# A change to a kernel

A Trainium2 kernel in raw Bass for eight cores. Each change is traced through the code before it is run; then its result is given, and at the end why.

## The inputs

From the reference program:

~~~python
D_MODEL = 1024
BATCH = 1
SEQ = 128
DEPTH = 1
DEC_BATCH = 1
DEC_SEQ = 2048
PAST_LEN = 256
GRID_W = 64
CHUNK = 128
D_A = 1024
H_A = 4
DH_A = D_A // H_A
D_B = 1024
G_B = 4
DG_B = D_B // G_B
N_IF = 2 * 2 * H_A
N_IN = 5 * D_A + N_IF + 3 * D_B + 2 * D_MODEL
EPS = 1e-6
kernel_name = "hybrid_mlstm_gmlp_diffusion_step"
_drawn_inputs = setup_inputs
def setup_inputs(seed: int = 0) -> dict:
    key = jax.random.key(seed)
    ks = jax.random.split(key, 20)
    nrm = lambda k, shape, s: jax.random.normal(k, shape, jnp.float32) * s
    f_bias = jnp.linspace(3.0, 6.0, H_A, dtype=jnp.float32)
    b_if = jnp.stack([nrm(ks[9], (DEPTH, 2, H_A), 0.1),
                      f_bias + nrm(ks[10], (DEPTH, 2, H_A), 0.1)], axis=2)
    return {
        "x_prompt": nrm(ks[0], (BATCH, SEQ, D_MODEL), 1.0),
        "x_sample": nrm(ks[1], (DEC_BATCH, DEC_SEQ, D_MODEL), 1.0),
        "c": nrm(ks[2], (DEC_BATCH, D_MODEL), 1.0),
        "state_C": nrm(ks[3], (DEC_BATCH, DEPTH, 2, H_A, DH_A, DH_A), 0.5),
        "state_n": nrm(ks[4], (DEC_BATCH, DEPTH, 2, H_A, DH_A), 0.5),
        "state_m": nrm(ks[5], (DEC_BATCH, DEPTH, 2, H_A), 1.0),
        "c_ctx": nrm(ks[6], (D_MODEL,), 1.0),
        "norm_g": 1.0 + nrm(ks[7], (DEPTH, D_MODEL), 0.02),
        "w_ada": nrm(ks[8], (DEPTH, D_MODEL, 3 * D_MODEL), 0.5 * D_MODEL ** -0.5),
        "b_ada": nrm(ks[11], (DEPTH, 3 * D_MODEL), 0.02),
        "w_in": nrm(ks[12], (DEPTH, D_MODEL, N_IN), D_MODEL ** -0.5),
        "b_if": b_if,
        "g_sgu": 1.0 + nrm(ks[13], (DEPTH, D_B), 0.02),
        "w_s": nrm(ks[14], (DEPTH, G_B, CHUNK, CHUNK), CHUNK ** -0.5),
        "b_s": 1.0 + nrm(ks[15], (DEPTH, G_B, CHUNK), 0.1),
        "w_proj_a": nrm(ks[16], (DEPTH, D_A, D_MODEL), D_A ** -0.5),
        "w_proj_b": nrm(ks[17], (DEPTH, D_B, D_MODEL), D_B ** -0.5),
        "w_out": nrm(ks[18], (DEPTH, D_MODEL, D_MODEL), D_MODEL ** -0.5),
        "norm_f": 1.0 + nrm(ks[19], (D_MODEL,), 0.02),
    }
def setup_inputs(seed=0):
    import zlib
    import numpy as np
    out = dict(_drawn_inputs(seed))
    spreads = {}
    factors = {'state_C': 8.0,
     'state_n': 4.378,
     'state_m': 6.591,
     'g_sgu': 8.0,
     'b_s': 4.942,
     'norm_f': 2.84}
    for name, (base, spread) in spreads.items():
        noise = np.random.default_rng([zlib.crc32(name.encode()), seed]).standard_normal(out[name].shape)
        drawn = base * np.exp(spread * noise) if base else spread * noise
        out[name] = __import__('jax').numpy.asarray(drawn.astype(out[name].dtype))
    for name, factor in factors.items():
        out[name] = (out[name] * factor).astype(out[name].dtype)
    return out
~~~

## The kernel

This version passes the check below. Parts that the changes do not touch are left out, as marked.

~~~python
from contextlib import ExitStack
import numpy as np
import concourse.bass as bass
from concourse import mybir
F32 = mybir.dt.float32
F32R = mybir.dt.float32r
ALU = mybir.AluOpType
ACT = mybir.ActivationFunctionType
AX = mybir.AxisListType
CORES = 8
P = 128
D = 1024
KT = D // P
H = 4
DH = D // H
DV = DH + 2
DE = DH + 1
HT = DH // P
N_IF = 4 * H
# ... lines 20 to 22 left out
CTXO = P // CORES
TOK = CTXO + OWN
# ... lines 25 to 28 left out
PAIRS = KT // 2
PER_PAIR = 4
MOD_UNITS = PAIRS * PER_PAIR
# ... lines 32 to 41 left out
class Step:
    def __init__(self, kind, j, g, units, i):
        self.kind, self.j, self.g, self.units, self.i, self.p = kind, j, g, units, i, i % 2
def make_steps():
    steps, unit = [], 0
# ... lines 47 to 57 stand in the diff
            steps.append(Step(kind, j, g, units, len(steps)))
    return steps, unit
STEPS, UNITS = make_steps()
FIRST = {}
# ... lines 62 to 64 left out
LATE = FIRST["vb"]
# ... lines 66 to 75 left out
def spills_before(slot, n):
    return sum(m < n and at == slot for m, (_, at) in SPILL.items())
# ... lines 78 to 94 stand in the diff
                  ("rolemask", 2 * REM * H), ("cmask", 2 * CTXO), ("cupto", 2 * CTXO), ("pair_if", N_IF), ("b_if", N_IF), ("m0", 2 * H),
                  ("g_sgu", KT), ("norm_f", KT)):
    CONST[_name] = (_at, _at + _n)
# ... lines 98 to 100 left out
def build(nc):
    def given(name, shape):
        return nc.dram_tensor(name, shape, F32, kind="ExternalInput").ap()
    def result(name, shape):
# ... lines 105 to 110 stand in the diff
    x_rem = given("x_rem", [REM, P, KT, P])
    c_cols = given("c_cols", [P, KT, 2])
    consts = given("consts", [P, N_CONST])
# ... lines 114 to 117 left out
    ws_ctx = given("ws_ctx", [P, H, CTXO])
    state0 = given("state0", [H, P, 2, HT, DE])
    y_out = result("y_out", [P, KT, TOK])
# ... lines 121 to 126 stand in the diff
        return top.enter_context(nc.semaphore(name))
    def sb(stack, name, shape, dt=F32):
        return stack.enter_context(nc.sbuf_tensor(name, shape, dt))
    with top:
        def same_place(stack, *tensors):
            made = []
            for name, shape, dt in tensors[:-1]:
                with nc.sbuf_tensor(name, shape, dt) as t:
                    made.append(t)
            return made + [sb(stack, *tensors[-1])]
        def raw_and_part(stack, name, shape):
            return same_place(stack, (name + "_raw", shape, F32), (name, shape, F32R))
        cst = sb(top, "cst", [P, N_CONST])
        hown_raw, hown = zip(*(raw_and_part(top, f"hown{r}", [P, KT, HO]) for r in range(2)))
        whi = sb(top, "whi", [P, RING - 1, UNIT], F32R)
# ... lines 142 to 151 stand in the diff
        neghalf = sb(top, "neghalf", [P, 1])
        with nc.sbuf_tensor("if_rows", [2 * N_IF, 4 * P], F32) as if_rows:
# ... lines 154 to 167 left out
        ident, ones, pair_if, sum_parts = (const(n) for n in ("ident", "ones", "pair_if", "sum_parts"))
# ... lines 169 to 172 left out
        b_ada, norm_g, g_sgu, norm_f = (const(n) for n in ("b_ada", "norm_g", "g_sgu", "norm_f"))
# ... lines 174 to 177 left out
        with ExitStack() as st:
# ... lines 179 to 181 left out
            rdiag0 = sb(st, "rdiag0", [P, TOK])
# ... lines 183 to 190 left out
        with ExitStack() as st:
            rdiag = sb(st, "rdiag", [P, 2, 2 * P])
            csil = sb(st, "csil", [P, KT, 32])
# ... lines 194 to 206 left out
        late = ExitStack()
        NK = OWN + P
        kT = sb(late, "kT", [P, KT, NK])
        vN = sb(late, "vN", [P, OWNC + 1, H, DE])
        qT = sb(late, "qT", [P, KT, TOK])
        Sh = [sb(late, f"Sh{s}", [P, 2, HT, DE]) for s in range(2)]
        gateA, yahi = raw_and_part(late, "yahi", [P, KT, TOK])
        yT, uz, yblo = same_place(late, ("yT", [P, KT, TOK], F32), ("uz", [P, KT, TOK], F32), ("yblo", [P, KT, TOK], F32R))
        mg_sum, mglo = raw_and_part(late, "mglo", [P, KT, TOK])
        ga_ring = [sb(late, f"ga_ring{s}", [P, 2, TOK]) for s in range(2)]
        haT, yalo = raw_and_part(late, "yalo", [P, KT, TOK])
# ... lines 218 to 224 stand in the diff
        Gb = sb(late, "Gb", [P, 2, OWN])
        sc = sb(late, "sc", [P, 2, OWN])
        pr = sb(late, "pr", [P, 2, 3 * P])
# ... lines 228 to 234 stand in the diff
        cA = sb(late, "cA", [P, 2 * H, CTXO])
        cgm = sb(late, "cgm", [P, 1])
        cdiag = sb(late, "cdiag", [P, P])
# ... lines 238 to 241 left out
        cden = sb(late, "cden", [P, 2 * H, CTXO])
        cps = sb(late, "cps", [P, H, CTXO])
        yacc = sb(late, "yacc", [P, 2, TOK])
        zrow = sb(late, "zrow", [H, OWN])
# ... lines 246 to 251 stand in the diff
        side2 = top.enter_context(nc.psum_tensor("side2", [P, 512], F32))
# ... lines 253 to 266 stand in the diff
            sem(n) for n in ("sq_done", "tree_step", "tree_done", "ss_done", "ms_done", "pow_done", "diag_done", "bcast_done", "xhat_done",
                             "h32_done", "hhi_done", "h_ready", "half_made"))
        first_sq, first_tree, pair32, pair_hi, pair_ready = (sem(n) for n in ("first_sq", "first_tree", "pair32", "pair_hi", "pair_ready"))
        stage_act, stage_dve, rows_full, rows_copied, gates_done = (
            sem(n) for n in ("stage_act", "stage_dve", "rows_full", "rows_copied", "gates_done"))
        spilled = [sem(f"spilled{s}") for s in range(3)]
        chain, dve_step = sem("chain"), sem("dve_step")
        kv_done, kv_hi, kv_lo, own_done = sem("kv_done"), sem("kv_hi"), sem("kv_lo"), sem("own_done")
        s_loaded, s_init, s_made = [sem(f"s_loaded{s}") for s in range(2)], sem("s_init"), sem("s_made")
        s_stored = [sem(f"s_stored{s}") for s in range(2)]
        kT_made, v_made, vb_made = sem("kT_made"), sem("v_made"), sem("vb_made")
        late_loaded = {n: sem(f"late_{n}") for n in ("small", "q", "o", "u", "gb", "xown")}
        ga_loaded = [sem(f"ga_loaded{s}") for s in range(2)]
        sh_loaded = [sem(f"sh_loaded{s}") for s in range(2)]
        z_sig, pb_made = sem("z_sig"), sem("pb_made")
        vss_done, vms_done, vpow_done, ws_scaled = sem("vss_done"), sem("vms_done"), sem("vpow_done"), sem("ws_scaled")
        g_made, sc_made, arg_made, e_made, p_made, qs_made, hn_made, cm_made, cg_made = (
            sem(n) for n in ("g_made", "sc_made", "arg_made", "e_made", "p_made", "qs_made", "hn_made", "cm_made", "cg_made"))
        em_arg, em_made, cem_arg, cem_made, carg_made, ce_made, cp_made, cps_made = (
            sem(n) for n in ("em_arg", "em_made", "cem_arg", "cem_made", "carg_made", "ce_made", "cp_made", "cps_made"))
        kec_made, cst_copied, m_stored = sem("kec_made"), sem("cst_copied"), sem("m_stored")
        cst_stored = sem("cst_stored")
        yb32, yb_hi, yb_made, ya32, ya_hi, ya_made, mg32, mg_hi, mg_made = (
            sem(n) for n in ("yb32", "yb_hi", "yb_made", "ya32", "ya_hi", "ya_made", "mg32", "mg_hi", "mg_made"))
# ... lines 291 to 294 left out
        def w_part(r, n):
            if SLOT[n] == RING - 1:
                return (whi_end, wlo_end)[r][:, :]
            return (whi, wlo)[r][:, SLOT[n], :]
        def w_mod_at(m):
            return mod_a[:, m, :] if m < MOD_LATE else mod_b[:, m - MOD_LATE, :]
# ... lines 301 to 314 left out
        def roots(u):
            at = 2 * (u % 2) if u else 4
# ... lines 317 to 322 left out
        STEP_OF = [0, 1] + [3 + (u - 2) * 9 // 4 for u in range(2, NU)]
# ... lines 324 to 330 left out
        for n, (first, last) in enumerate(MODULATED):
            at = STEP_OF[last] + 3
# ... lines 333 to 340 left out
        GROUPED = [(0, 3, 1)] + [(3 + at, min(4, REM - at), 1 + min(at + 4, REM)) for at in range(0, REM, 4)]
# ... lines 342 to 357 left out
        def block_done(eng, s):
            if s.kind == "kv" and s.g < GROUPS - 1:
                eng.wait_ge(kv_done, s.j * (GROUPS - 1) + s.g + 1)
            else:
                eng.wait_ge(w_used, s.units[-1] + 1)
        def block_read(s):
# ... lines 364 to 371 stand in the diff
        def chunk_number(s, c):
            return (s.j * GROUPS + s.g) * 2 + c
        with nc.Block() as block:
            @block.sync
            def _(sp):
                def load(n):
                    if BEFORE[n] is not None:
                        sp.wait_ge(w_used, BEFORE[n] + 1)
# ... lines 380 to 386 stand in the diff
                    if s.kind not in OUT_TO:
                        return
                    to, slot = SPILL[s.i - FIRST["q"]]
                    sp.wait_ge(*block_read(s))
                    sp.dma_start(own_d[to][:, 2 * s.j:2 * s.j + 2, :], stage[slot]).then_inc(spilled[slot], 16)
                sp.dma_start(cT[:, :, :], c_cols).then_inc(c_loaded, 16)
                sp.dma_start(x0, x_own).then_inc(x_loaded[0], 16)
                sp.dma_start(cst[:, 0:N_FIRST], consts[:, 0:N_FIRST]).then_inc(const_loaded, 16)
                load_mod(0)
                load_mod(1)
                sp.dma_start(wif, w_if).then_inc(wif_loaded, 16)
# ... lines 398 to 402 left out
                sp.dma_start(x1, x_ctx).then_inc(x_loaded[1], 16)
                load(3)
                sp.dma_start(cst[:, N_FIRST:], consts[:, N_FIRST:]).then_inc(more_const_loaded, 16)
# ... lines 406 to 409 left out
                sp.wait_ge(m_used, MOD_UNITS)
# ... lines 411 to 416 left out
                    for u, k in X_AT[i]:
                        load_x(u, k)
# ... lines 419 to 424 stand in the diff
                sp.wait_ge(y_stored, 16 * KT // 2)
            @block.gpsimd
            def _(pool):
# ... lines 428 to 430 left out
                nc.gpsimd.memset(csil[:, :, :], 0.0).then_inc(c_zero, 1)
# ... lines 432 to 448 left out
                def power(u):
                    pool.wait_ge(ms_done, u + 1)
                    if u:
                        nc.gpsimd.tensor_tensor(roots(u), roots(u), neghalf[:, 0:1].broadcast_to([P, len(token_tiles(u))]), ALU.pow).then_inc(pow_done, 1)
                        return
                    for t, (lo, hi) in enumerate(token_tiles(u)):
# ... lines 455 to 460 stand in the diff
                    power(u)
                def load_state(h):
                    if h < 2:
                        pool.wait_ge(chain, 20)
                        pool.wait_ge(w_used, KV_UNITS)
# ... lines 466 to 471 left out
                for h in range(H):
                    pool.wait_ge(s_made, GROUPS * (h + 1))
                    pool.dma_start(state_d[h], state[h % 2]).then_inc(s_stored[h % 2], 16)
                    if h + 2 < H:
                        load_state(h + 2)
                pool.wait_ge(w_used, STEPS[LAST_KV].units[-1] + 1)
# ... lines 478 to 482 left out
                def after(step):
                    pool.wait_ge(w_used, STEPS[LATE + step].units[-1] + 1)
                small = late_loaded["small"]
                for place, source in ((sel[:, :, :], select), (wsT[:, :, :], ws_t), (wsC[:, :, :], ws_ctx), (trim[:, :, :], tri)):
                    pool.dma_start(place, source).then_inc(small, 16)
# ... lines 488 to 506 stand in the diff
                    pool.dma_start(ga_ring[s][:, :, :], own_d[3][:, 2 * s:2 * s + 2, :]).then_inc(ga_loaded[s], 16)
                for h in range(2, H):
                    pool.wait_ge(hn_made, h - 1)
                    pool.dma_start(Sh[h % 2][:, :, :, :], state_d[h]).then_inc(sh_loaded[h % 2], 16)
# ... lines 511 to 513 left out
                pool.dma_start(xown[:, :, :], x_own).then_inc(late_loaded["xown"], 16)
# ... lines 515 to 526 left out
                for h in range(H):
                    if h < 2:
                        pool.wait_ge(mg32, h + 1)
                        pool.dma_start(ga_ring[h][:, :, :], own_d[3][:, 2 * h + 4:2 * h + 6, :]).then_inc(ga_loaded[h], 16)
# ... lines 531 to 542 left out
            def _(act):
# ... lines 544 to 605 left out
                def hook(name, arg):
# ... lines 607 to 621 left out
                    elif name == "mix" and arg == KT - 1:
                        act.wait_ge(yb32, KT)
                        nc.scalar.activation(ybhi[:, :, :], uz[:, :, :], ACT.Copy).then_inc(yb_hi, 1)
                def high_ya(n):
                    lo, hi = YA_TILES[n]
                    act.wait_ge(ya32, n + 1)
                    nc.scalar.activation(yahi[:, lo:hi, :], haT[:, lo:hi, :], ACT.Copy).then_inc(ya_hi, 1)
                def hooks(i):
                    for name, arg in HOOKS.get(i - 1, []):
                        hook(name, arg)
                        if (name, arg) in YA_AFTER:
# ... lines 633 to 640 stand in the diff
                high_pair(0)
                high_pair(1)
# ... lines 643 to 647 left out
                for s in STEPS:
# ... lines 649 to 675 left out
                    if i == FIRST["kT"]:
                        act.wait_ge(vb_made, 4)
                        for c in range(OWNC + 1):
                            if c:
                                act.wait_ge(vss_done, c)
                            nc.scalar.activation(wss[:, :, :].rearrange("p g t -> p (g t)")[:, 0:D], vb[:, c, :], ACT.Square,
                                                 accum_out=vss[:, 0, c:c + 1]).then_inc(vss_done, 1)
                evacuate(STEPS[-1])
            @block.tensor
            def _(pe):
                uses = [0] * 4
                def take(b):
                    if uses[b]:
                        pe.wait_ge(side_read[b], uses[b])
                    elif b < 2:
                        pe.wait_ge(s_made, H * GROUPS)
                    elif b == 2:
                        pe.wait_ge(xhat_done, NU)
                    else:
                        pe.wait_ge(chain, 20)
                    uses[b] += 1
                    return side[b]
                def full(inst, b):
# ... lines 699 to 705 stand in the diff
                    for k in range(4):
                        q = 32 * k
                        last = nc.tensor.matmul(blk[1][q:q + 32, j % 2, cols], csil[:, 4 * half + k, :], w_mod_at(m)[:, k * DH:(k + 1) * DH],
                                                start=(half == 0), stop=(half == 1), tile_position=(0, q))
                    last.then_inc(m_used, 1)
                def first_products(s, K):
                    uu, k = K // 4, K % 4
# ... lines 713 to 717 left out
                    return last
                def block_products(s, between):
# ... lines 720 to 736 stand in the diff
                            if s.g == 0:
                                pe.wait_ge(w_split, n + 1)
                            for c in range(2):
                                for k in range(2):
                                    K = 2 * uu + k
# ... lines 742 to 745 left out
                            if s.g == GROUPS - 1 and uu < 3:
                                last.then_inc(w_used, 1)
                        last.then_inc(w_used if s.g == GROUPS - 1 else kv_done, 1)
                    elif s.kind in ("v", "vb"):
                        for c in range(OWNC + 1):
                            lo = CTXO + c * P
                            out = b[:, c // 2, (c % 2) * DH:(c % 2 + 1) * DH]
                            for uu, n in enumerate(s.units):
                                pe.wait_ge(w_split, n + 1)
                                for k in range(4):
                                    K = 4 * uu + k
# ... lines 757 to 759 left out
                                if c == OWNC:
                                    last.then_inc(w_used, 1)
                    else:
# ... lines 763 to 766 left out
                        for uu, n in enumerate(s.units):
# ... lines 768 to 771 left out
                            for f in range(2):
                                for k in range(4):
                                    K = 4 * uu + k
# ... lines 775 to 807 left out
                def gates(n):
                    first, chunks, units = GROUPED[n]
# ... lines 810 to 816 left out
                    for K in range(KT):
                        at = 2 * N_IF * K
# ... lines 819 to 846 left out
                def hook(name, arg):
                    if name == "scores":
                        h = arg
                        out = take(2)
# ... lines 851 to 857 stand in the diff
                        out = take(0)
                        for c in range(OWNC):
# ... lines 860 to 863 left out
                    elif name == "heads":
# ... lines 865 to 868 left out
                        pe.wait_ge(sh_loaded[h % 2], 16 * (h // 2 + 1))
# ... lines 870 to 892 left out
                    elif name == "mix":
# ... lines 894 to 899 left out
                        for c in range(OWNC):
                            span = slice(CTXO + c * P, CTXO + (c + 1) * P)
# ... lines 902 to 907 stand in the diff
                                last = nc.tensor.matmul(out[:, h * CTXO:(h + 1) * CTXO], kT[:, HT * h + a, OWN:NK], qT[:, HT * h + a, 0:CTXO],
                                                        start=(a == 0), stop=(a == HT - 1))
# ... lines 910 to 913 left out
                    elif name == "cheads":
                        pe.wait_ge(cps_made, 1)
                        out = take(3)
                        for k in range(KT):
# ... lines 918 to 929 stand in the diff
                            last = nc.tensor.transpose(out[:, a * P:(a + 1) * P], kT[:, HT * arg + a, OWN:NK], ident)
                        full(last, 3)
# ... lines 932 to 938 left out
                pe.wait_ge(c_silu, 1)
# ... lines 940 to 1032 left out
            def _(dve):
                uses = [0] * 4
                chained = 0
                def then(inst):
                    nonlocal chained
                    chained += 1
                    inst.then_inc(dve_step, 1)
                    dve.wait_ge(dve_step, chained)
# ... lines 1041 to 1043 left out
                def filled(b):
                    uses[b] += 1
                    dve.wait_ge(side_full[b], uses[b])
                    return side[b]
# ... lines 1048 to 1087 left out
                def make_mod(j):
# ... lines 1089 to 1092 left out
                    nc.vector.scalar_tensor_tensor(out=modA[:, two, :], in0=modT[:, 4 * j + 2:4 * j + 4, :], scalar=1.0,
                                                   in1=norm_g[:, two].unsqueeze(2).broadcast_to([P, 2, 2]),
                                                   op0=ALU.add, op1=ALU.mult).then_inc(mod_made, 1)
# ... lines 1096 to 1105 left out
                def low_pair(j):
                    two = slice(2 * j, 2 * j + 2)
                    dve.wait_ge(pair_hi, j + 1)
                    nc.vector.tensor_tensor(hown[1][:, two, 0:TOK], hown_raw[1][:, two, 0:TOK], hown[0][:, two, 0:TOK].bitcast(F32),
                                            ALU.subtract).then_inc(pair_ready, 1)
                def low(c):
                    dve.wait_ge(hhi_done, c + 2)
                    nc.vector.tensor_tensor(chunk_part(1, c), chunk_raw(1, c), chunk_part(0, c).bitcast(F32), ALU.subtract).then_inc(h_ready, 1)
# ... lines 1114 to 1123 stand in the diff
                        then(nc.vector.tensor_tensor(stage[n % 3], stage[n % 3], b[:, :, 0:TOK], ALU.mult))
                        nc.vector.tensor_tensor(stage[(n - 1) % 3], stage[(n - 1) % 3], stage[n % 3], ALU.mult).then_inc(stage_dve, 1)
                    elif s.kind == "kv":
                        for c in range(2):
# ... lines 1128 to 1131 left out
                            nc.vector.tensor_tensor(vslot[m % SLOTS][1][:, 0:DH], b[:, c, DH:2 * DH],
                                                    vslot[m % SLOTS][0][:, 0:DH].bitcast(F32), ALU.subtract).then_inc(kv_lo, 1)
# ... lines 1134 to 1137 left out
                    elif s.kind == "pb":
                        block_done(dve, s)
                        if s.j == 0:
                            dve.wait_ge(late_loaded["gb"], 16)
                        nc.vector.tensor_tensor(mg_sum[:, two, :], mg_sum[:, two, :], b[:, :, 0:TOK], ALU.mult).then_inc(pb_made, 1)
                    elif s.kind == "pa":
# ... lines 1144 to 1149 left out
                        nc.vector.tensor_tensor(mg_sum[:, two, :], mg_sum[:, two, :], ga, ALU.add).then_inc(mg32, 1)
                    elif s.kind == "out":
# ... lines 1152 to 1157 stand in the diff
                                last = nc.vector.scalar_tensor_tensor(out=yT[:, ft, lo:hi], in0=b[:, f, lo:hi],
                                                                      scalar=modT[:, 2 * KT + ft, j:j + 1], in1=xown[:, ft, lo:hi],
                                                                      op0=ALU.mult, op1=ALU.add)
                        last.then_inc(y_made, 1)
                def merged_low(s):
                    two = slice(2 * s.j, 2 * s.j + 2)
                    dve.wait_ge(mg_hi, s.j + 1)
                    nc.vector.tensor_tensor(mglo[:, two, :], mg_sum[:, two, :], mghi[:, two, :].bitcast(F32), ALU.subtract).then_inc(mg_made, 1)
# ... lines 1166 to 1293 left out
                def hook(name, arg):
# ... lines 1295 to 1343 left out
                    elif name == "mix":
# ... lines 1345 to 1354 left out
                        if k == KT - 1:
                            dve.wait_ge(yb_hi, 1)
                            nc.vector.tensor_tensor(yblo[:, :, :], uz[:, :, :], ybhi[:, :, :].bitcast(F32), ALU.subtract).then_inc(yb_made, 1)
                    elif name == "cscores":
# ... lines 1359 to 1368 left out
                        dve.sem_inc(side_read[3], 1)
                    elif name == "cden":
# ... lines 1371 to 1375 left out
                        nc.vector.tensor_tensor(flat, flat, got, ALU.max).then_inc(side_read[3], 1)
                        dve.wait_ge(side_read[3], uses[3])
                        then(nc.vector.reciprocal(flat, flat))
                        then(nc.vector.tensor_tensor(cP[:, :, :], cP[:, :, :], cden[:, :, :], ALU.mult))
                        nc.vector.tensor_tensor(cps[:, :, :], cP[:, 0:H, :], cP[:, H:2 * H, :], ALU.add).then_inc(cps_made, 1)
                    elif name == "cheads":
# ... lines 1382 to 1393 stand in the diff
                            nc.vector.tensor_scalar(kec[:, d, :], got[:, 0:DH], EXc[:, d * H + arg:d * H + arg + 1], None,
                                                    ALU.mult).then_inc(kec_made, 1)
                        dve.wait_ge(kec_made, 2 * arg + 2)
                        dve.sem_inc(side_read[3], 1)
                    elif name == "cstate":
                        for b in range(4):
                            nc.vector.tensor_copy(Sh[arg % 2][:, b // 2, b % 2, :], filled(b)[:, 0:DE]).then_inc(side_read[b], 1)
# ... lines 1401 to 1418 stand in the diff
                take_rows(0)
                diagonal(0)
# ... lines 1421 to 1427 left out
                dve.wait_ge(wif_hi, 1)
                nc.vector.tensor_tensor(few_if[1], wif, few_if[0].bitcast(F32), ALU.subtract).then_inc(wif_split, 1)
# ... lines 1430 to 1441 left out
                for s in STEPS:
# ... lines 1443 to 1449 left out
                    for n in GATES_AT[i - 1] if i else []:
# ... lines 1451 to 1454 left out
                        nc.vector.tensor_copy(if_rows[:, 0:w], side[1][0:2 * N_IF, 0:w]).then_inc(rows_copied, 1)
# ... lines 1456 to 1477 left out
                    for k, n in enumerate(ahead(s)):
                        split(n)
# ... lines 1480 to 1485 stand in the diff
                        chain_slots()
                    for c in LOW_AT[i]:
                        low(c)
                    if i == FIRST["kT"] + 1:
                        dve.wait_ge(vss_done, OWNC + 1)
                        nc.vector.tensor_scalar(vss[:, 1, :], vss[:, 0, :], 1.0 / D, EPS, ALU.mult, ALU.add).then_inc(vms_done, 1)
                    if i == FIRST["kT"] + 2:
                        dve.wait_ge(vpow_done, 1)
                        dve.wait_ge(late_loaded["small"], 16 * 5)
# ... lines 1495 to 1512 left out
def tiles(w, lo, n):
    return w[:, lo:lo + n].reshape(KT, P, n).transpose(1, 0, 2)
def head_order(core):
    return [(core // 2 + h) % H for h in range(H)]
# ... lines 1517 to 1523 stand in the diff
    source.update({k: (w, 0) for k, w in mine.items()})
    out = np.empty((UNITS, P, UNIT), np.float32)
# ... lines 1526 to 1534 stand in the diff
            t = tiles(w, lo + s.j * DH, DH)
        per = KT // len(s.units)
        for k, n in enumerate(s.units):
            out[n] = t[:, k * per:(k + 1) * per, :].reshape(P, UNIT)
    return out
def lay_mod(w_ada):
    out = np.empty((MOD_UNITS, P, UNIT), np.float32)
    for j in range(PAIRS):
        t = np.concatenate([tiles(w_ada, j * DH, DH), tiles(w_ada, D + j * DH, DH)], axis=2)
        for uu in range(PER_PAIR):
# ... lines 1545 to 1550 stand in the diff
    return cols[:, order]
def masks(core):
    s = np.arange(P)
# ... lines 1554 to 1556 left out
    before = np.arange(REM) < core * OWNC
# ... lines 1558 to 1563 left out
def kernel(x_prompt, x_sample, c, state_C, state_n, state_m, c_ctx, norm_g, w_ada, b_ada, w_in, b_if,
# ... lines 1565 to 1570 left out
        return f(v).reshape(-1, P).T
    def feature_major(x):
        return np.ascontiguousarray(x.T.reshape(KT, P, x.shape[0]).transpose(1, 0, 2))
# ... lines 1574 to 1579 stand in the diff
        "ws_t": np.ascontiguousarray(f(w_s)[0].transpose(2, 0, 1)),
    }
# ... lines 1582 to 1588 left out
               "g_sgu": column(f(g_sgu)[0]), "norm_f": column(norm_f)}
    in_maps, units = [], {}
# ... lines 1591 to 1597 stand in the diff
        other = np.concatenate([xs[:o0], xs[o0 + OWN:]], axis=0)
        every = {**masks(core), **vectors, "b_if": rows(f(b_if)[0][:, :, order]), "m0": rows(f(state_m)[0, 0][:, order])}
# ... lines 1600 to 1622 left out
~~~

## The check

Each version is built for the chip and then run in the instruction-level simulator with its race detector on. The run must end, and the outputs must be finite and agree with the reference within bounds. A version can fail by a data race, a semaphore race, a deadlock, NaN or inf, wrong values, a read of memory that it has not written, or a refusal by the build. The simulator fills memory that was never written with NaN and refuses most reads of bytes that still belong to an earlier tile.

## Change 1, to the kernel above

~~~diff
--- before.py
+++ after.py
@@ -47,11 +47,10 @@
     order = [("q", j) for j in range(4)]
     order += [(k, j) for j in range(4) for k in ("o", "z")] + [(k, j) for j in range(4) for k in ("u", "zb")]
     order += [(k, j) for k in ("ga", "gb") for j in range(4)] + [("kv", h) for h in range(H)]
-    order += [(k, j) for k in ("vb", "kT", "v") for j in range(4)]
-    order += [("pb", 0), ("pb", 1), ("gate", 0), ("pb", 2), ("gate", 1), ("pb", 3)]
-    order += [(k, j) for k in ("pa", "out") for j in range(4)]
+    order += [("vb", j) for j in range(4)] + [(k, j) for j in range(4) for k in ("kT", "v")]
+    order += [(k, j) for k in ("pb", "pa", "out") for j in range(4)]
     for kind, j in order:
-        n = 4 if kind in ("gate", "kv") else 2
+        n = 4 if kind == "kv" else 2
         units = list(range(unit, unit + n))
         unit += n
         for g in range(REM // 2 if kind == "kv" else 1):
@@ -78,17 +77,20 @@
 def staged_before(n, by_act):
     return sum((s.kind in BY_ACT) == by_act for s in FIRST_PART[:n])
 HOOKS = {i: [] for i in range(len(STEPS) + 1)}
-_v = FIRST["v"]
 for _at, _name, _arg in [
-        (-2, "mix", 0), (-2, "mix", 1), (-2, "mix", 2), (-2, "mix", 3), (-1, "mix", 4), (-1, "mix", 5), (-1, "mix", 6), (-1, "mix", 7),
-        (0, "scores", 0), (0, "cscores", 0), (1, "heads", 0), (2, "scores", 1), (2, "turn", 0), (2, "cden", 0), (3, "heads", 1),
-        (4, "scores", 2), (4, "turn", 1), (4, "cheads", 0), (5, "heads", 2), (6, "scores", 3), (6, "turn", 2), (7, "heads", 3),
-        (8, "turn", 3), (8, "ckeys", 0), (9, "cstate", 0), (10, "gate", 0)]:
-    HOOKS[_v + _at].append((_name, _arg))
+        (5, "scores", 0), (6, "mix", 0), (6, "mix", 1), (6, "mix", 2), (6, "mix", 3), (6, "heads", 0),
+        (7, "mix", 4), (7, "mix", 5), (7, "mix", 6), (7, "mix", 7), (7, "turn", 0), (7, "scores", 1), (8, "heads", 1),
+        (9, "turn", 1), (9, "scores", 2), (10, "heads", 2), (11, "turn", 2), (11, "scores", 3), (11, "cscores", 0),
+        (12, "heads", 3), (12, "cden", 0), (13, "cheads", 0), (13, "turn", 3), (14, "ckeys", 0), (15, "cstate", 0)]:
+    HOOKS[LATE + _at].append((_name, _arg))
 Y_TILES = ((0, P), (P, 2 * P), (2 * P, TOK))
 Y_BANKS = (2, 0, 1)
-YA_AFTER = (("cheads", 0), ("turn", 2), ("turn", 3))
-YA_TILES = ((0, 4), (4, 6), (6, 8))
+YA_AFTER = (("cheads", 0), ("turn", 3))
+YA_TILES = ((0, 6), (6, 8))
+GATE_DOTS = {2: [0], 3: [1, 2], 4: [3, 4], 5: [5], 6: [6], 7: [7]}
+LATE_UNIT = STEPS[LATE].units[0]
+GATE_LOADS = {LATE_UNIT + 4: [0, 1], LATE_UNIT + 5: [2, 3], LATE_UNIT + 10: [4], LATE_UNIT + 11: [5], LATE_UNIT + 12: [6], LATE_UNIT + 14: [7]}
+GATE_BUFS = 4
 CONST = {}
 _at = 0
 for _name, _n in (("ident", P), ("ones", P), ("sum_parts", 2), ("b_ada", 3 * KT), ("norm_g", KT), ("upto", 2 * P), ("role", 2 * REM * H),
@@ -105,6 +107,7 @@
         return nc.dram_tensor(name, shape, F32, kind="ExternalOutput").ap()
     w_units = given("w_units", [UNITS, P, UNIT])
     w_mod = given("w_mod", [MOD_UNITS, P, UNIT])
+    w_gate = given("w_gate", [KT, P, D])
     w_if = given("w_if", [P, KT, N_IF])
     x_own = given("x_own", [P, KT, TOK])
     x_ctx = given("x_ctx", [P, KT, P])
@@ -121,6 +124,7 @@
     state_out = result("state_out", [P, 2, HT, DE])
     m_out = result("m_out", [1, 2 * H])
     own_d = nc.dram_tensor("own_d", [len(OUT_TO), P, KT, TOK], F32, kind="Internal").ap()
+    csil_d = nc.dram_tensor("csil_d", [P, KT, 2], F32, kind="Internal").ap()
     state_d = nc.dram_tensor("state_d", [H, P, 2, HT, DE], F32, kind="Internal").ap()
     top = ExitStack()
     def sem(name):
@@ -142,10 +146,8 @@
         wraw, wlo = raw_and_part(top, "wlo", [P, RING - 1, UNIT])
         cT, csig = (sb(top, n, [P, KT, 2]) for n in ("cT", "csig"))
         C0 = KT * 2 * N_IF
-        CE = C0 + KT * 4
-        few = sb(top, "few", [P, CE - 4 + P], F32R)
+        few = sb(top, "few", [P, C0 - 2 * N_IF + P], F32R)
         few_if = [few[:, 0:C0].rearrange("p (k r n) -> p k r n", k=KT, r=2)[:, :, r, :] for r in range(2)]
-        few_c = [few[:, C0:CE].rearrange("p (k r n) -> p k r n", k=KT, r=2)[:, :, r, :] for r in range(2)]
         modT = sb(top, "modT", [P, 3 * KT, 2])
         modA = sb(top, "modA", [P, KT, 2])
         rcol = sb(top, "rcol", [P, 4 + 3])
@@ -218,7 +220,7 @@
         ybhi, mghi, vb = same_place(late, ("ybhi", [P, KT, TOK], F32R), ("mghi", [P, KT, TOK], F32R), ("vb", [P, OWNC + 1, D], F32))
         trim = sb(late, "trim", [P, 2, 3 * P])
         sel = sb(late, "sel", [H, H, P])
-        gate_rows, bsr = same_place(late, ("gate_rows", [4, 2 * 512], F32), ("bsr", [P, H, TOK], F32))
+        bsr = sb(late, "bsr", [P, H, TOK])
         wsT = sb(late, "wsT", [P, H, P])
         wsC = sb(late, "wsC", [P, H, CTXO])
         wss = sb(late, "wss", [P, H, TOK])
@@ -228,7 +230,8 @@
         qs = sb(late, "qs", [P, 2, HT, OWN])
         hn = sb(late, "hn", [P, OWNC, DH])
         den = sb(late, "den", [P, 4, 2])
-        zs = [sb(late, f"zs{s}", [P, 2, TOK]) for s in range(2)]
+        zs_both = sb(late, "zs", [P, 2, 2, TOK])
+        zs = [zs_both[:, s, :, :] for s in range(2)]
         vss = sb(late, "vss", [P, 2, OWNC + 1])
         CM = sb(late, "CM", [H, 2, OWN])
         em = sb(late, "em", [P, 2, OWNC, H])
@@ -246,6 +249,9 @@
         kec = Gb
         mixt = yacc[:, 1, :]
         xown = qT
+        gate_w = [t[:, :, :].rearrange("p k t -> p (k t)")[:, b * D:(b + 1) * D] for t in (yT, mg_sum) for b in range(2)]
+        csil_rows = haT[:, :, :].rearrange("p k t -> p (k t)")[:, 0:2 * D].rearrange("p (f j) -> p f j", j=2)
+        products = zs_both[:, :, :, :].rearrange("p s f t -> p (s f t)")[:, 0:D]
         late.close()
         blk = [top.enter_context(nc.psum_tensor(f"blk{p}", [P, 2, 512], F32)) for p in range(2)]
         side01 = top.enter_context(nc.psum_tensor("side01", [P, 2, 512], F32))
@@ -253,14 +259,15 @@
         side3 = top.enter_context(nc.psum_tensor("side3", [P, 512], F32))
         side = [side01[:, 0, :], side01[:, 1, :], side2[:, :], side3[:, :]]
         w_loaded = [sem(f"w_loaded{s}") for s in range(RING)]
-        m_loaded = [sem(f"m_loaded{n}") for n in range(MOD_UNITS)]
+        m_loaded = [sem(f"m_loaded{n}") for n in range(MOD_UNITS // 2)]
         m_used = sem("m_used")
         w_hi, w_split, w_used = sem("w_hi"), sem("w_split"), sem("w_used")
         side_full = [sem(f"side_full{b}") for b in range(4)]
         side_read = [sem(f"side_read{b}") for b in range(4)]
         const_loaded, more_const_loaded, c_loaded, wif_loaded = sem("const_loaded"), sem("more_const_loaded"), sem("c_loaded"), sem("wif_loaded")
-        c_sig, c_zero, c_silu, c_hi, c_split, wif_hi, wif_split = (
-            sem(n) for n in ("c_sig", "c_zero", "c_silu", "c_hi", "c_split", "wif_hi", "wif_split"))
+        c_sig, c_zero, c_silu, wif_hi, wif_split = (sem(n) for n in ("c_sig", "c_zero", "c_silu", "wif_hi", "wif_split"))
+        csil_stored, csil_loaded, gate_dots = sem("csil_stored"), sem("csil_loaded"), sem("gate_dots")
+        gate_loaded = [sem(f"gate_loaded{b}") for b in range(GATE_BUFS)]
         rows_taken, mod_turned, mod_made = sem("rows_taken"), sem("mod_turned"), sem("mod_made")
         x_loaded = [sem(f"x_loaded{u}") for u in range(NU)]
         sq_done, tree_step, tree_done, ss_done, ms_done, pow_done, diag_done, bcast_done, xhat_done, h32_done, hhi_done, h_ready, half_made = (
@@ -364,8 +371,6 @@
             if FIRST["q"] <= s.i < FIRST["kv"]:
                 by_act = s.kind in BY_ACT
                 return stage_act if by_act else stage_dve, staged_before(s.i - FIRST["q"] + 1, by_act)
-            if s.kind == "gate":
-                return rows_taken, PAIRS + s.j + 1
             if s.kind == "kv":
                 return kv_lo, chunk_number(s, 1) + 1
             return {"kT": kT_made, "v": v_made, "vb": vb_made, "pb": pb_made, "pa": mg32, "out": y_made}[s.kind], s.j + 1
@@ -380,7 +385,7 @@
                     sp.dma_start(w_raw(n), w_units[n]).then_inc(w_loaded[SLOT[n]], 16)
                 def load_mod(j):
                     for m in range(PER_PAIR * j, PER_PAIR * (j + 1)):
-                        sp.dma_start(w_mod_at(m), w_mod[m]).then_inc(m_loaded[m], 16)
+                        sp.dma_start(w_mod_at(m), w_mod[m]).then_inc(m_loaded[m // 2], 16)
                 def load_x(u, k):
                     sp.dma_start(h_raw(1, u)[:, k, :, :], x_rem[2 * (u - 2) + k]).then_inc(x_loaded[u], 16)
                 def spill(s):
@@ -419,6 +424,13 @@
                 spill(STEPS[FIRST["kv"] - 1])
                 for n in range(KV_UNITS + RING - 1, UNITS):
                     load(n)
+                    if n == LATE_UNIT + 4:
+                        sp.wait_ge(csil_stored, 16)
+                        sp.dma_start(csil_rows, csil_d.rearrange("p k j -> (p k) j").unsqueeze(0).broadcast_to([P, D, 2])).then_inc(csil_loaded, 16)
+                    for k in GATE_LOADS.get(n, []):
+                        if k >= GATE_BUFS:
+                            sp.wait_ge(gate_dots, k - GATE_BUFS + 1)
+                        sp.dma_start(gate_w[k % GATE_BUFS], w_gate[k]).then_inc(gate_loaded[k % GATE_BUFS], 16)
                 for f in range(0, KT, 2):
                     sp.wait_ge(y_scaled, f + 2)
                     sp.dma_start(y_out[:, f:f + 2, :], yT[:, f:f + 2, :]).then_inc(y_stored, 16)
@@ -455,6 +467,8 @@
                         w = hi - lo
                         last = nc.gpsimd.tensor_tensor(roots(u)[0:w, t:t + 1], roots(u)[0:w, t:t + 1], neghalf[0:w, 0:1], ALU.pow)
                     last.then_inc(pow_done, 1)
+                pool.wait_ge(c_silu, 1)
+                pool.dma_start(csil_d, csig[:, :, :]).then_inc(csil_stored, 16)
                 power(0)
                 for u in range(1, NU):
                     tree(u)
@@ -488,19 +502,20 @@
                 after(0)
                 pool.dma_start(bsr[:, :, :], b_s).then_inc(small, 16)
                 after(1)
-                pool.dma_start(uz[:, :, :], own_d[2]).then_inc(late_loaded["u"], 16)
+                pool.dma_start(qT[:, :, :], own_d[0]).then_inc(late_loaded["q"], 16)
                 after(2)
-                pool.dma_start(qT[:, :, :], own_d[0]).then_inc(late_loaded["q"], 16)
+                pool.dma_start(Sh[0][:, :, :, :], state_d[0]).then_inc(sh_loaded[0], 16)
                 after(3)
-                pool.dma_start(Sh[0][:, :, :, :], state_d[0]).then_inc(sh_loaded[0], 16)
+                pool.dma_start(Sh[1][:, :, :, :], state_d[1]).then_inc(sh_loaded[1], 16)
+                after(4)
+                pool.dma_start(gateA[:, :, :], own_d[1]).then_inc(late_loaded["o"], 16)
                 pool.wait_ge(vms_done, 1)
                 nc.gpsimd.tensor_tensor(vss[:, 1, :], vss[:, 1, :], neghalf[:, 0:1].broadcast_to([P, OWNC + 1]),
                                         ALU.pow).then_inc(vpow_done, 1)
-                after(5)
-                pool.dma_start(Sh[1][:, :, :, :], state_d[1]).then_inc(sh_loaded[1], 16)
-                after(6)
-                pool.dma_start(gateA[:, :, :], own_d[1]).then_inc(late_loaded["o"], 16)
+                pool.wait_ge(gate_dots, 6)
+                pool.dma_start(uz[:, :, :], own_d[2]).then_inc(late_loaded["u"], 16)
                 after(7)
+                pool.wait_ge(gate_dots, KT)
                 pool.dma_start(mg_sum[:, :, :], own_d[4]).then_inc(late_loaded["gb"], 16)
                 after(8)
                 for s in range(2):
@@ -633,8 +648,6 @@
                             high_ya(YA_AFTER.index((name, arg)))
                 act.wait_ge(c_loaded, 16)
                 nc.scalar.activation(csig[:, :, :], cT[:, :, :], ACT.Sigmoid).then_inc(c_sig, 1)
-                act.wait_ge(c_silu, 1)
-                nc.scalar.activation(few_c[0], csil[:, :, 0:2], ACT.Copy).then_inc(c_hi, 1)
                 square(0)
                 act.wait_ge(wif_loaded, 16)
                 nc.scalar.activation(few_if[0], wif, ACT.Copy).then_inc(wif_hi, 1)
@@ -699,7 +712,7 @@
                     inst.then_inc(side_full[b], 1)
                 def mod_products(m):
                     j, uu = m // PER_PAIR, m % PER_PAIR
-                    pe.wait_ge(m_loaded[m], 16)
+                    pe.wait_ge(m_loaded[m // 2], 32)
                     if uu == 0 and j >= 2:
                         pe.wait_ge(rows_taken, j - 1)
                     half, cols = uu % 2, slice((uu // 2) * DH, (uu // 2 + 1) * DH)
@@ -720,17 +733,7 @@
                     b = blk[s.p]
                     if s.i >= 2:
                         pe.wait_ge(*block_read(STEPS[s.i - 2]))
-                    if s.kind == "gate":
-                        for uu, n in enumerate(s.units):
-                            pe.wait_ge(w_split, n + 1)
-                            for k in range(2):
-                                K = 2 * uu + k
-                                at = C0 + 4 * K
-                                for r in (1, 0):
-                                    last = nc.tensor.matmul(b[:, 0, :], few[:, at:at + P], w_part(r, n)[:, k * 512:(k + 1) * 512],
-                                                            start=(K == 0 and r == 1), stop=(K == KT - 1 and r == 0))
-                            last.then_inc(w_used, 1)
-                    elif s.kind == "kv":
+                    if s.kind == "kv":
                         if s.j == 0:
                             pe.wait_ge(h_ready, 1 + 2 * s.g + 2)
                         for uu, n in enumerate(s.units):
@@ -851,7 +854,7 @@
                         if h == 0:
                             pe.wait_ge(late_loaded["small"], 16 * 5)
                             pe.wait_ge(late_loaded["q"], 16)
-                            pe.wait_ge(kT_made, 4)
+                        pe.wait_ge(kT_made, h + 1)
                         for d in range(2):
                             last = nc.tensor.matmul(out[:, d * OWN:(d + 1) * OWN], sel[:, h, :], CM[:, d, :], start=True, stop=True)
                         full(last, 2)
@@ -902,6 +905,7 @@
                             last = nc.tensor.matmul(out[:, span], vb[:, c, cols], wss[:, g, span], start=True, stop=True)
                         full(last, b)
                     elif name == "cscores":
+                        pe.wait_ge(kT_made, H)
                         out = take(3)
                         for h in range(H):
                             for a in range(HT):
@@ -918,12 +922,6 @@
                             last = nc.tensor.matmul(out[:, k * CTXO:(k + 1) * CTXO], vN[:, OWNC, k // HT, (k % HT) * P:(k % HT + 1) * P],
                                                     cps[:, k // HT, :], start=True, stop=True)
                         full(last, 3)
-                    elif name == "gate":
-                        pe.wait_ge(rows_taken, 6)
-                        out = take(0)
-                        for n in range(KT):
-                            last = nc.tensor.transpose(out[:, 4 * n:4 * n + 4], gate_rows[:, n * P:(n + 1) * P], ident[0:4, 0:4])
-                        full(last, 0)
                     elif name == "ckeys":
                         out = take(3)
                         for a in range(HT):
@@ -1114,10 +1112,7 @@
                 def evacuate(s):
                     b = blk[s.p]
                     two = slice(2 * s.j, 2 * s.j + 2)
-                    if s.kind == "gate":
-                        block_done(dve, s)
-                        nc.vector.tensor_copy(gate_rows[:, s.j * 512:(s.j + 1) * 512], b[0:4, 0, :]).then_inc(rows_taken, 1)
-                    elif s.kind in ("z", "zb"):
+                    if s.kind in ("z", "zb"):
                         n = s.i - FIRST["q"]
                         dve.wait_ge(z_sig, sum(t.kind in ("z", "zb") for t in FIRST_PART[:n + 1]))
                         dve.wait_ge(*block_read(STEPS[s.i - 1]))
@@ -1152,6 +1147,7 @@
                         block_done(dve, s)
                         if s.j == 0:
                             dve.wait_ge(late_loaded["xown"], 16)
+                            dve.wait_ge(gate_dots, KT + 1)
                         for f in range(2):
                             ft = 2 * s.j + f
                             for lo, hi, j in ((0, CTXO, 0), (CTXO, TOK, 1)):
@@ -1382,12 +1378,6 @@
                         nc.vector.tensor_tensor(haT[:, :, 0:CTXO], filled(3)[:, 0:KT * CTXO].rearrange("p (k t) -> p k t", k=KT),
                                                 gateA[:, :, 0:CTXO], ALU.mult).then_inc(side_read[3], 1)
                         dve.wait_ge(side_read[3], uses[3])
-                    elif name == "gate":
-                        parts = filled(0)[:, 0:4 * KT].rearrange("p (k r j) -> p k r j", r=2, j=2)
-                        gate = modT[:, 2 * KT:, :]
-                        then(nc.vector.tensor_tensor(gate, parts[:, :, 0, :], b_ada[:, 2 * KT:].unsqueeze(2).broadcast_to([P, KT, 2]), ALU.add))
-                        nc.vector.tensor_tensor(gate, parts[:, :, 1, :], gate, ALU.add).then_inc(side_read[0], 1)
-                        dve.wait_ge(side_read[0], uses[0])
                     elif name == "ckeys":
                         got = filled(3)
                         for d in range(2):
@@ -1401,18 +1391,31 @@
                         for b in range(4):
                             dve.wait_ge(side_read[b], uses[b])
                         dve.sem_inc(cst_copied, 1)
+                def gate_dot(k):
+                    dve.wait_ge(csil_loaded, 16)
+                    dve.wait_ge(gate_loaded[k % GATE_BUFS], 16 * (k // GATE_BUFS + 1))
+                    col = 2 * KT + k
+                    if k:
+                        dve.wait_ge(gate_dots, k)
+                    for j in range(2):
+                        last = nc.vector.scalar_tensor_tensor(out=gate_w[k % GATE_BUFS] if j else products, in0=gate_w[k % GATE_BUFS], scalar=1.0, in1=csil_rows[:, :, j],
+                                                              op0=ALU.mult, op1=ALU.mult, accum_out=modT[:, col, j:j + 1])
+                    last.then_inc(gate_dots, 1)
+                    if k == KT - 1:
+                        dve.wait_ge(gate_dots, KT)
+                        nc.vector.tensor_tensor(modT[:, 2 * KT:, :], modT[:, 2 * KT:, :], b_ada[:, 2 * KT:].unsqueeze(2).broadcast_to([P, KT, 2]),
+                                                ALU.add).then_inc(gate_dots, 1)
                 def low_ya(n):
                     lo, hi = YA_TILES[n]
                     dve.sem_inc(ya32, 1)
                     dve.wait_ge(ya_hi, n + 1)
                     nc.vector.tensor_tensor(yalo[:, lo:hi, :], haT[:, lo:hi, :], yahi[:, lo:hi, :].bitcast(F32), ALU.subtract).then_inc(ya_made, 1)
-                then(nc.vector.memset(rdiag0[:, 0:P - 4], 0.0))
-                nc.vector.tensor_copy(few[:, CE:], rdiag0[:, 0:P - 4])
+                then(nc.vector.memset(rdiag0[:, 0:P - 2 * N_IF], 0.0))
+                nc.vector.tensor_copy(few[:, C0:], rdiag0[:, 0:P - 2 * N_IF])
                 dve.wait_ge(c_sig, 1)
                 dve.wait_ge(c_zero, 1)
-                nc.vector.tensor_tensor(csil[:, :, 0:2], cT[:, :, :], csig[:, :, :], ALU.mult).then_inc(c_silu, 1)
-                dve.wait_ge(c_hi, 1)
-                nc.vector.tensor_tensor(few_c[1], csil[:, :, 0:2], few_c[0].bitcast(F32), ALU.subtract).then_inc(c_split, 1)
+                then(nc.vector.tensor_tensor(csig[:, :, :], cT[:, :, :], csig[:, :, :], ALU.mult))
+                nc.vector.tensor_copy(csil[:, :, 0:2], csig[:, :, :]).then_inc(c_silu, 1)
                 first_squares()
                 dve.wait_ge(const_loaded, 16)
                 mean_square(0)
@@ -1480,6 +1483,8 @@
                         if k == 0:
                             for u in ROOTS_AT[i]:
                                 diagonal(u)
+                    for k in GATE_DOTS.get(i - LATE, []):
+                        gate_dot(k)
                     for u in SCALED_AT[i]:
                         scale(u)
                     if i == FIRST["kv"]:
@@ -1517,7 +1522,7 @@
 def by_head(w, lo, axis, order):
     at = lo + (np.array(order)[:, None] * DH + np.arange(DH)).ravel()
     return np.take(w, at, axis=axis)
-def lay_units(w_ada, w_in, w_pa, w_pb, w_out, order):
+def lay_units(w_in, w_pa, w_pb, w_out, order):
     mine = {k: by_head(w_in, lo, 1, order) for k, lo in (("q", Q0), ("kT", K0), ("v", V0), ("o", O0), ("z", Z0))}
     mine["pa"] = by_head(w_pa, 0, 0, order)
     source = {"u": (w_in, U0), "ga": (w_in, GA0), "gb": (w_in, GB0), "vb": (w_in, VB0), "zb": (w_in, ZB0), "pb": (w_pb, 0), "out": (w_out, 0)}
@@ -1526,9 +1531,7 @@
     for s in STEPS:
         if s.g:
             continue
-        if s.kind == "gate":
-            t = tiles(w_ada, 2 * D + s.j * 512, 512)
-        elif s.kind == "kv":
+        if s.kind == "kv":
             t = np.concatenate([tiles(mine["kT"], s.j * DH, DH), tiles(mine["v"], s.j * DH, DH)], axis=2)
         else:
             w, lo = source[s.kind]
@@ -1545,6 +1548,8 @@
             half, e = uu % 2, uu // 2
             out[PER_PAIR * j + uu] = t[:, 4 * half:4 * half + 4, e * DH:(e + 1) * DH].reshape(P, UNIT)
     return out
+def lay_gate(w_ada):
+    return np.ascontiguousarray(w_ada[:, 2 * D:].reshape(KT, P, KT, P).transpose(2, 3, 1, 0).reshape(KT, P, D))
 def mod_columns(cols):
     pairs = np.arange(KT).reshape(PAIRS, 2)
     order = [c for two in pairs for c in (*two, *(KT + two))] + list(range(2 * KT, 3 * KT))
@@ -1574,6 +1579,7 @@
     xp, xs = f(x_prompt)[0], f(x_sample)[0]
     shared = {
         "w_mod": lay_mod(f(w_ada)[0]),
+        "w_gate": lay_gate(f(w_ada)[0]),
         "x_ctx": feature_major(xp),
         "c_cols": np.ascontiguousarray(np.stack([column(c_ctx), column(f(c)[0])], axis=2)),
         "select": np.ascontiguousarray(np.broadcast_to(np.eye(H, dtype=np.float32)[:, :, None], (H, H, P))),
@@ -1591,7 +1597,7 @@
     for core in range(CORES):
         order = head_order(core)
         if core % 2 == 0:
-            units = {"w_units": lay_units(f(w_ada)[0], f(w_in)[0], f(w_proj_a)[0], f(w_proj_b)[0], f(w_out)[0], order)}
+            units = {"w_units": lay_units(f(w_in)[0], f(w_proj_a)[0], f(w_proj_b)[0], f(w_out)[0], order)}
         if_cols = f(w_in)[0][:, IF0:IF0 + N_IF].reshape(D, 2, 2, H)[:, :, :, order].reshape(D, N_IF)
         o0 = core * OWN
         own = np.concatenate([xp[core * CTXO:(core + 1) * CTXO], xs[o0:o0 + OWN]], axis=0)
~~~

### Trace

1. Hunks in order.
- Steps: `gate` is gone; `kT` and `v` interleave; every kind but `kv` takes 2 units.
- `HOOKS` is re-timed from `LATE`; `YA_TILES` drops from three tiles to two; `GATE_DOTS`, `GATE_LOADS` and `GATE_BUFS` are new.
- DRAM: `w_gate`, `csil_d`. SBUF: `few` is shorter, `gate_rows` is removed, and `zs_both` replaces two `zs`.
- Views: `gate_w` over `yT` and `mg_sum`, `csil_rows` over `haT`, `products` over `zs_both`.
- Semaphores: `m_loaded` is halved, `c_hi`/`c_split` go, and `csil_stored`, `csil_loaded`, `gate_dots`, `gate_loaded` arrive.
- SP loads `csil_rows` and `gate_w`; Pool stores `csil_d` and reorders its late loads.
- PE: `m_loaded` waits 32, the gate products go, `scores` waits `kT_made` h+1, and `cscores` waits H.
- DVE: `gate_dot`, `csig` in place, and a wait before `out`. Host: `lay_gate`.

2. Sizes. TOK = 16 + 256 = 272, so `haT`, `yT` and `mg_sum` hold 8·272 = 2176 floats. `csil_rows` takes 2048, and two `gate_w` buffers of 1024 take 2048. `zs_both` has 2·2·272 = 1088, so `products` of 1024 fits. `zs[s]` is still [P, 2, TOK]. `few` has 256 − 32 + 128 = 352 columns; the last gates slice starts at 32·7 = 224 and, if 128 wide, ends at 352. The pad copy writes 256:352 from `rdiag0[:, 0:96]`, which the chained memset filled. No column is left unwritten once `wif_split` fills 0:256. Space shrinks.

3. Semaphore total: 8 + 2 go, 3 + 4 come. For `m_loaded[m // 2]`, the two DMAs of units 2a and 2a+1 raise it to 32, and the wait is for 32. `load_mod(j)` issues four units together, so an even unit waits only for its neighbour in the same call. Both must be complete at 32, which avoids the trap of a partial count.

4. `csig`. ACT's sigmoid gives `c_sig`. DVE then multiplies in place inside `then`, copies into `csil[:, :, 0:2]` after `c_zero`, and raises `c_silu`. Pool waits `c_silu` and stores. Can Pool starve DVE? The memset that raises `c_zero` precedes this wait in Pool's stream. No later write to `csig` is shown. Were `c_hi` and `c_split` needed by anything kept? `few_c` served only the removed gate products.

5. Arithmetic. `csil_d` is [p, k, j], flattened "(p k)", so the inner index is 8p + k. `lay_gate` reshapes to (k_in, p_in, k_out, p_out) and transposes to (k_out, p_out, p_in, k_in), giving inner index 8·p_in + k_in. These match. Dot k yields output feature 128k + p at `modT[:, 2 * KT + k, j]`, which `out` reads as column `2 * KT + ft`. The bias columns agree. In0, in1 and out are fp32 [P, 1024] SBUF operands over all partitions, so both inputs start in one quadrant. The Trainium skill does not say how `accum_out` combines for this instruction; a sum is what the code intends.

6. DVE hazards inside `gate_dot`. j=0 writes `products` and reads `gate_w`; j=1 writes over its own in0. The j=1 write follows the j=0 read on one queue with no wait between them, and it goes over exactly the view that j=1 itself reads. Dot k+1 waits `gate_dots` k before rewriting `products`. The final add waits `gate_dots` 8, so the accumulator columns have landed, and raises it to 9. `out` waits KT + 1 = 9. The VectorE page's stale read-after-write warning is met by these waits.

7. Buffers. Dots 0..3 use buffers 0..3 and wait 16; dots 4..7 wait 32. SP issues load 4 after `gate_dots` 1, load 5 after 2, load 6 after 3, load 7 after 4. Each frees exactly its own buffer. Then `uz` overwrites `yT`: `gate_dots` 6 means dots 4 and 5, the last on buffers 0 and 1, are over. `mg_sum` waits 8, covering buffers 2 and 3.

8. Could SP's new waits lock the ring? SP at LATE_UNIT+10 waits for dot 0, which DVE runs in step LATE+2 from loads issued at LATE_UNIT+4. At LATE_UNIT+14 it waits for four dots, reached in step LATE+4 (units 8, 9), and dot 3 depends on the load issued at +5. Dot 7, in step LATE+7, needs the load after unit 14, the first unit of that same step. Nothing points forward.

9. Pool's order. q after LATE+1, Sh0, Sh1, gateA after LATE+4, then `vms_done` from DVE step LATE+5, and `vpow_done` before the `gate_dots` 6 wait. DVE needs `vpow_done` in LATE+6, and dots 0..5 finish in LATE+5. The `u` load comes next, and `mix` starts from hook 6. `gate_dots` 8 comes in LATE+7, before the `gb` use in `pb` at LATE+12. No cycle appears. Refilling `Sh` for h=2 waits `hn_made` 1, from heads 0 at hook 6, well before heads 2 at hook 10.

10. `haT` holds `csil_rows` until dot 7 in step LATE+7. The first `haT` writer is turn 0, in HOOKS[LATE+7]. ACT reads `HOOKS.get(i - 1, [])`, so hooks run one step on. If DVE does the same, turn 0 runs in step LATE+8 on the queue that ran dot 7. DVE's own call site is left out. `zs` users are left out too.

11. May SP write `haT`, `yT` and `mg_sum` that early? These late buffers overlay memory of the kv phase. Pool waits explicitly for `STEPS[LAST_KV].units[-1] + 1`; SP has only the wait in `load(LATE_UNIT + 4)`, `BEFORE[n] + 1`. With five ring slots in plain rotation the previous user of that slot is unit LATE_UNIT−1, the last kv unit, and the write is ordered. With six it would be LATE_UNIT−2 and open to a race. RING, SLOT and BEFORE are left out, so this stays unsettled, although +4 is exactly the first safe unit for five slots.

12. Hooks. kT0, v0, kT1, v1, ... sit at LATE+4..11. scores h sits at 5, 7, 9, 11, each one after kT h at 4, 6, 8, 10, with the wait h+1. heads h sits at 6, 8, 10, 12 after v at 5, 7, 9, 11, the same distance as heads 0 had before. `cscores` waits for all four kT. cheads at 13 follows v3 at 11.

13. `yahi` shares memory with `gateA`. After cheads, `high_ya(0)` writes tiles 0..5; turns 0..2 have read their tiles and cheads has read the context columns. Turn 3 reads only tiles 6, 7 and precedes `high_ya(1)`. `ya_made` now reaches 2; the PE wait for `pa` is left out, and a fixed 3 there would hang.

14. `xown = qT` is loaded after left-out lines, while `cscores`, now at hook 11 behind scores 3, reads qT later than before. A wait on heads 3 would cover it through PE order; a wait on scores 3 would not. The printed lines do not decide it.

15. Weighing. No printed line gives a certain fault. The riskiest new access is SP's early write into `haT` and `yT`, which the ring wait in `load(LATE_UNIT + 4)` should close; next comes the moved `cscores` read of `qT`. The layout, counts and buffer reuse all agree, so a pass is expected, with a data race as the likeliest alternative.

Verdict before the run: it passes the check (chance of passing: 74 in 100).

### Result

The version passed the check. It also gave the right result on a Trainium2 chip.

## Why change 1 passed

A near version failed with a data race:

~~~text
RaceCondition: Single-core race (core 0)
WRITE(zs) without proper synchronization with prior op WRITE(zs) which is DVE instruction #429, but this WRITE is only synchronized with DVE instructions through #420.
Prior Instruction I-7276 : DVE TensorScalarPtr out=[dt.float32@zs_set:[[1088, 128], [1, 1024]], dt.float32@modT_set+32:[[48, 128], [1, 1]]] in=[dt.float32@yT_set:[[2176, 128], [1, 1024]], 1, dt.float32@yalo_raw_set:[[2176, 128], [2, 1024]]] op0=AluOpType.mult reverse0=False op1=AluOpType.mult reverse1=False apply_transpose=False is_tensor_scalar_addr=False is_scalar_tensor_tensor=True is_tensor_tensor_scan=False negate_second_output=False 
[cut]
~~~

From that version to this one:

~~~diff
--- before.py
+++ after.py
@@ -1396,6 +1396,8 @@
                     dve.wait_ge(gate_loaded[k % GATE_BUFS], 16 * (k // GATE_BUFS + 1))
                     col = 2 * KT + k
+                    if k:
+                        dve.wait_ge(gate_dots, k)
                     for j in range(2):
-                        last = nc.vector.scalar_tensor_tensor(out=products, in0=gate_w[k % GATE_BUFS], scalar=1.0, in1=csil_rows[:, :, j],
+                        last = nc.vector.scalar_tensor_tensor(out=gate_w[k % GATE_BUFS] if j else products, in0=gate_w[k % GATE_BUFS], scalar=1.0, in1=csil_rows[:, :, j],
                                                               op0=ALU.mult, op1=ALU.mult, accum_out=modT[:, col, j:j + 1])
                     last.then_inc(gate_dots, 1)
~~~

The easiest place to break is the unread scratch `products`, a view of `zs_both`. In the near version both trips of `for j in range(2)` wrote it, and no wait on `gate_dots` separated the trips or one dot from the next.

The message names the first write: `modT_set+32` is column 16, j=0, so k=0, with `yT_set` at offset 0 as in0. It is the first trip of `gate_dot(0)`. The second write is cut off; it is likely the j=1 trip of the same dot, which wrote `zs` next. The rule comes from the message: two DVE writes to the same bytes need synchronization, and queue order alone did not satisfy the detector, even though nothing reads the data.

Two edits keep it right. `out=gate_w[k % GATE_BUFS] if j else products` sends j=1 to the operand it has just consumed, so each dot writes `products` once. `dve.wait_ge(gate_dots, k)` under `if k:` holds dot k until the j=1 instruction of dot k-1 has completed, and that instruction follows its j=0 on the in-order queue. Spoiling `gate_w` is safe: j=1 is its last reader, and each refill waits `gate_dots, k - GATE_BUFS + 1`.

The VectorE page of the Trainium skill says that the next op waits for the pipe to empty, but also that a next op that is not held starts earlier, so harm from the near version on a chip is unclear; not run.

The trace in hindsight. The forecast was right. Step 6 decided it: it separates the j=0 and j=1 outputs and finds the wait before `products` is rewritten. Its count is off by one, though: dot k waits for `gate_dots` k, so dot k+1 waits for k+1. A wait for only k would leave dot k unfinished when `products` is rewritten.

Step 8 is false: "Nothing points forward". Dot 4 runs in step LATE+4 (units 8, 9), but its load is issued after `load(LATE_UNIT + 10)`, the first unit of step LATE+5. It completes because the weight load runs ahead through the ring and the SP wait is only for dot 0.

Step 11 rested on a guessed five-slot ring, step 10 on DVE's unseen hook call, and steps 13 and 14 left the `ya_made` and `qT` waits open. The pass settles these for the simulator; the correct chip run shows no harm there.

To carry over. When fused multiply-and-accumulate DVE instructions dump an unused product into shared scratch, check every pair of consecutive writes to that scratch for a wait or a different destination. If the dump goes over an input, check that this is the input's last read, that every earlier read of it is behind a wait or an explicit drain or, as here, is on the same engine and of exactly the view that the instruction itself reads and overwrites, and that its refill waits.
